# A change to a kernel

A Trainium2 kernel in raw Bass. Each change is traced through the code before it is run; then its result is given, and at the end why.

## The inputs

From the reference program:

~~~python
D_MODEL = 2048
BATCH = 1
SEQ = 256
DEPTH = 1
D_MIX = D_MODEL
D_LRU = D_MIX // 2
D_RET = D_MIX - D_LRU
LRU_BLOCKS = 8
LRU_BLOCK_W = D_LRU // LRU_BLOCKS
CONV_W = 4
LRU_C = 8.0
RET_HEADS = 8
RET_HD = D_RET // RET_HEADS
CHUNK = 128
ROPE_BASE = 10000.0
D_FF = ((8 * D_MODEL + 3 * 256 - 1) // (3 * 256)) * 256
EPS = 1e-6
SPLITS = (D_LRU, 2 * D_LRU, 2 * D_LRU + D_RET, 2 * D_LRU + 2 * D_RET, 2 * D_LRU + 3 * D_RET)
D_IN = 2 * D_LRU + 4 * D_RET
GRID_W = 64
CTX_LEN = 256
D_SGU = D_MODEL // 4
SGU_HEADS = 4
SGU_HD = D_SGU // SGU_HEADS
SGU_CHUNK = 128
D_MLSTM = D_MODEL // 2
MLSTM_HEADS = 4
MLSTM_HD = D_MLSTM // MLSTM_HEADS
MLSTM_CHUNK = 128
QK_CONV = 3
D_POOL = D_MODEL // 4
POOL_WINDOWS = (2, 4, 8, 16)
POOL_GC = D_POOL // len(POOL_WINDOWS)
N_GATES = 2 * 2 * MLSTM_HEADS
OFF_U = 0
OFF_V = OFF_U + D_SGU
OFF_P = OFF_V + D_SGU
OFF_Q = OFF_P + D_POOL
OFF_O = OFF_Q + D_MLSTM
OFF_K = OFF_O + D_MLSTM
OFF_VM = OFF_K + D_MLSTM
OFF_G = OFF_VM + D_MLSTM
def setup_inputs(seed=0):
    out = dict(first_inputs(seed))
    for name, value in second_inputs(seed + 1).items():
        if name != "x":
            out[name + "_2"] = value
    return out
def setup_inputs(seed=0):
    import zlib
    import numpy as np
    out = dict(_drawn_inputs(seed))
    spreads = {}
    factors = {'ln1_w': 2.794,
     'conv_b': 3.105,
     'gate_a_b': 64.0,
     'gate_x_b': 55.733,
     'ret_gn_w': 6.287,
     'ln2_w': 3.99,
     'final_norm_w': 2.784,
     'ctx_2': 4.078,
     'c_ctx_2': 4.571,
     'ada_b_2': 2.953,
     'norm_mix_2': 4.089,
     'norm_ffn_2': 18.908,
     'sgu_norm_2': 8.0,
     'sgu_b_2': 4.675,
     'mlstm_norm_2': 42.419,
     'pool_scale_2': 3.384,
     'qk_conv_2': 3.285}
    for name, (base, spread) in spreads.items():
        noise = np.random.default_rng([zlib.crc32(name.encode()), seed]).standard_normal(out[name].shape)
        drawn = base * np.exp(spread * noise) if base else spread * noise
        out[name] = __import__('jax').numpy.asarray(drawn.astype(out[name].dtype))
    for name, factor in factors.items():
        out[name] = (out[name] * factor).astype(out[name].dtype)
    return out
~~~

## The kernel

This version passes the check below. Parts that the changes do not touch are left out, as marked.

~~~python
# ... lines 1 to 5 stand in the diff
ALU = mybir.AluOpType
ACT = mybir.ActivationFunctionType
AX = mybir.AxisListType
F32 = mybir.dt.float32
F32R = mybir.dt.float32r
U32 = mybir.dt.uint32
I32 = mybir.dt.int32
P = 128
NB = 2
T = NB * P
D = 2048
KT = D // P
EPS = 1e-6
CW = 512
CK = 4
CPT = KT // CK
# ... lines 22 to 40 left out
GRID_W = 64
MH = 4
MD = 256
# ... lines 44 to 62 left out
GROUPS = 4
# ... lines 64 to 69 left out
OUT_TILES = D // CW
# ... lines 71 to 105 left out
S_OUT2 = S_IN2 + W2_TILES * CPT
S_WQ = S_OUT2 + OUT_TILES * CPT
NCH = S_WQ + OUT_TILES * CPT
# ... lines 109 to 113 left out
Q_OUT2 = Q_IN2 + W2_TILES
Q_WQ = Q_OUT2 + OUT_TILES
# ... lines 116 to 124 left out
def pause(slots):
    for _ in range(slots):
        yield
def clock(now):
    at = [now]
    def until(slot):
        while at[0] < slot:
            at[0] += 1
            yield
    return until
# ... lines 135 to 144 left out
def lin(const, i=None, step=0):
    return const if i is None else i * step + const
def build(nc, a, out):
    with ExitStack() as ctx:
        sems = {}
        def sem(name):
            if name not in sems:
                sems[name] = ctx.enter_context(nc.semaphore(name))
            return sems[name]
# ... lines 154 to 172 left out
        def view(name, where, off, shape, dt=F32):
            return nc.alloc_sbuf_tensor_at(name, [P] + shape, dt, offset=arena_at + 4 * (region[where] + off))
        ident = view("ident", "ident", 0, [P])
        cols = view("cols", "cols", 0, [512])
        modt = view("modt", "modt", 0, [6 * KT, 2])
        X = view("X", "X", 0, [NB, D])
        UH = view("UH", "UH", 0, [KT, T], F32R)
        UL = view("UL", "UL", 0, [KT, T], F32R)
# ... lines 181 to 185 left out
        ACC = [bank[0:2], bank[2:4]]
        DB = bank[4:8]
        ALLB = DB + bank[0:4]
        small_at = [0]
        def tiny(name, shape, dt=F32):
            n = int(np.prod(shape))
            v = view(name, "small", small_at[0], shape, dt)
            small_at[0] += -(-n // 8) * 8
            assert small_at[0] <= 512
            return v
        def col(name, j=0, n=1, rows=P):
            o, w = COL[name]
            assert j + n <= w
            return cols[0:rows, o + j:o + j + n]
        ss = tiny("ss", [NB])
        ms = tiny("ms", [NB])
        rms = tiny("rms", [NB])
        rinv = tiny("rinv", [NB])
        x_rms = tiny("x_rms", [NB])
        sc_mix = tiny("sc_mix", [2, KT])
# ... lines 206 to 211 stand in the diff
        raw_landed = [sem(f"raw_landed{s}") for s in range(SLOTS_W)]
        ada_landed = [sem(f"ada_landed{s}") for s in range(ADA_SLOTS)]
        hi_ready, lo_ready, split_used = sem("hi_ready"), sem("lo_ready"), sem("split_used")
        acc_free_act, acc_free_dve = sem("acc_free_act"), sem("acc_free_dve")
# ... lines 216 to 222 stand in the diff
        rope = view("rope", "C", C1["rope"], [NB, 2, P // 2])
        lru_x = view("lru_x", "TMP", 0, [LB, T + CONV_W - 1])
# ... lines 225 to 268 left out
        XN2 = view("XN2", "P", 0, [NB, D])
# ... lines 270 to 280 left out
        gb1 = view("gb1", "TMP", 0, [D])
        gb2 = view("gb2", "TMP", D, [D])
        g_tmp = view("g_tmp", "MISC", 0, [NB, CW])
        sc_row = view("sc_row", "P", 4096, [D])
        sh_row = view("sh_row", "P", 6144, [D])
# ... lines 286 to 347 left out
        norm_sq = [(XN[:, 0, :], XN[:, 1, :]), (ada_out[:, :], ff_sq[:, :])] + [(ada_out[:, :], ctx_sq[:, :])] + [(XN[:, 0, :], XN[:, 1, :])] * 2 + \
                  [(XN2[:, 0, :], XN2[:, 1, :])]
        xn_made = [0, 0, 0, 1, 1, 2]
        O_LAST = S_OUT + (OUT_TILES - 1) * CPT
        C_LAST = S_CTX + (CTX_TILES - 1) * CPT
        def span(n):
            return slice(n * P, (n + 1) * P)
# ... lines 355 to 357 left out
        def last_of(x, d, n):
            t = (n + 1) * P - 1 if d == 0 else n * P
# ... lines 360 to 365 stand in the diff
            def load_chunk(c, s):
                sp.dma_start(raw[:, s, :], a["wstream"][c]).then_inc(raw_landed[s], 16)
            def load_x(r):
                w = slice(r * CW, (r + 1) * CW)
                sp.dma_start(X[:, :, w], a["x"].rearrange("o (b p) d -> p (o b) d", p=P)[:, :, w]).then_inc(x_landed[r], 16)
            load_x(0)
            sp.dma_start(ident[:, :], a["ident"]).then_inc(sem("ident_landed"), 16)
# ... lines 373 to 377 left out
            with sp.Fori(1, NCH // SLOTS_W) as i:
                for s in range(SLOTS_W):
                    sp.wait_ge(split_used, lin(s + 1 - SLOTS_W, i, SLOTS_W))
# ... lines 381 to 386 left out
        def _(pool):
# ... lines 388 to 411 left out
            with pool.Fori(0, ADA_LOOPS) as i:
                for m in range(9):
# ... lines 414 to 417 left out
                    pool.wait_ge(sem("ada_dots"), lin(used, i, len(ADA_STEP)))
                    load_ada(lin(C_STEP + m, i, 9), ada_slot(C_STEP + m))
# ... lines 420 to 424 left out
                pool.wait_ge(sem("ada_dots"), used)
                load_ada(C_END + m, ada_slot(C_END + m))
# ... lines 427 to 434 stand in the diff
                    if table == "u_tab" and s % GSTEP == 0:
                        pool.wait_ge(sem("idx_ready"), b * GROUPS + s // GSTEP + 1)
                        pool.sem_inc(sem("gathers"), 1)
                    if q < GATH:
                        pool.wait_ge(split_used, NCH - SLOTS_W + ROW_CHUNK[q])
                    else:
                        pool.wait_ge(*row_free(q - GATH))
                    pool.sem_inc(sem("gathers"), 1)
# ... lines 443 to 447 left out
        def _(pe):
            def products(n, banks, k0, nk, i, per, ah, al, blocks=NB, first=True, last=True):
                pe.wait_ge(lo_ready, lin(n + 1, i, per))
# ... lines 451 to 462 left out
            def tile(n, q, par, i=None, per=0, qper=0, work=iter(()), ready=None):
                pe.wait_ge(acc_free_act, lin(q + 1, i, qper))
                pe.wait_ge(acc_free_dve, lin(q + 1, i, qper))
                for m in range(CPT):
                    if ready is not None:
                        pe.wait_ge(*ready(m))
                    products(n + m, ACC[par], m * CK, CK, i, per, UH, UL, first=m == 0, last=m == CPT - 1)
                    next(work, None)
            def u_parts(call, least):
                return lambda m: (sem("u_ready"), KT * call + CK * max(m + 1, least))
            def linear_among(n0, q0, t0, tiles, work, ready=None):
                for t in range(t0, tiles):
# ... lines 475 to 486 stand in the diff
                        wait(j)
# ... lines 488 to 504 stand in the diff
                turn_part(r, X, bank[2 * r:2 * r + 2])
            def latents():
# ... lines 507 to 511 left out
            linear_among(S_IN, Q_IN, 0, W_IN_HEAD, latents(), ready=u_parts(0, 1))
            qT, kT = half(0), half(1)
            def kept(tiles):
                pe.wait_ge(acc_free_act, Q_IN + tiles + 2)
                pe.wait_ge(acc_free_dve, Q_IN + tiles + 2)
# ... lines 517 to 587 left out
                    pe.wait_ge(sem("u_ready"), KT + CK * (r - 1))
# ... lines 589 to 612 left out
                            pe.wait_ge(sem("u_ready"), KT + CK * (k + 1))
# ... lines 614 to 639 left out
                pe.wait_ge(sem("xn_ready"), NB * (xn_made[2] + 1))
# ... lines 641 to 646 left out
                pe.wait_ge(sem("u_ready"), KT * 2 + CK)
# ... lines 648 to 716 left out
                pe.wait_ge(sem("xn_ready"), NB * (xn_made[4] + 1))
# ... lines 718 to 720 left out
                        pe.wait_ge(sem("u_ready"), KT * 3 + CK * (r - 1))
# ... lines 722 to 727 left out
                pe.wait_ge(sem("u_ready"), KT * 4)
# ... lines 729 to 801 left out
            for step, d, n in L.steps:
                def weights(h):
                    pe.matmul(DB[h % 2][:, 0:P], ident[0:MH, h:h + 1].to_broadcast([MH, P]), L.b[:, d, span(n)], start=True,
                              stop=False)
                    pe.matmul(DB[h % 2][:, 0:P], ident[:, :], mask[:, d, :], start=False, stop=True).then_inc(
                        sem("arg_ps"), 1)
                weights(0)
                for h in range(MH):
# ... lines 810 to 813 left out
                    if x + h >= 2:
                        pe.wait_ge(sem("h_ready"), x + h - 1)
# ... lines 816 to 823 left out
                if step == 0:
                    pe.wait_ge(sem("h_ready"), x)
                    update(L, n)
# ... lines 827 to 857 stand in the diff
                    for b in range(NB):
                        for hp in range(2 * GH):
# ... lines 860 to 867 stand in the diff
                    if s == SHARE - 1:
                        pe.wait_ge(sem("row_used"), consumed(2 * b * SLOTS + SLOTS - 1))
                    pe.wait_ge(*row_landed(q))
                    pe.wait_ge(sem("diag_ready"), n + 1)
                    for c in range(D // CW):
                        mm = pe.matmul(bank[c], diag[:, n % 2, :], row(q)[:, c * CW:(c + 1) * CW], start=s == SHARE - 1,
# ... lines 874 to 876 left out
        def _(act):
            seq = Chain(act, "act_chain")
            def hi(n, i=None, per=0):
                if i is None and n >= NCH:
                    return
                act.wait_ge(raw_landed[n % SLOTS_W], lin(16 * (n // SLOTS_W + 1), i, 16 * per // SLOTS_W))
                act.activation(WH[:, n % SLOTS_W, :], raw[:, n % SLOTS_W, :], ACT.Copy).then_inc(hi_ready, 1)
            def tile(n, evacuate, i=None, per=0, work=iter(())):
                for m in range(CPT):
                    hi(n + LEAD + m, i, per)
# ... lines 887 to 900 stand in the diff
                for _ in work:
                    pass
            def to(dst, width):
                def evacuate(par, t):
                    act.activation(dst(t), ACC[par][0][:, 0:width], ACT.Copy).then_inc(acc_free_act, 1)
                return evacuate
            def nothing(par, t):
                act.sem_inc(acc_free_act, 1)
            def norm_rows(call):
                x, xn = norm_of[call]
                act.wait_ge(sem("norm_begins"), call + 1)
                act.activation(norm_sq[call][1], x[:, 1, :], ACT.Square, accum_out=ss[:, 1:2]).then_inc(sem("ss_ready"), 1)
                act.wait_ge(sem("ms_ready"), call + 1)
                act.activation(rms[:, :], ms[:, :], ACT.Sqrt).then_inc(sem("rms_ready"), 1)
# ... lines 915 to 933 stand in the diff
                    if used:
                        act.wait_ge(split_used, used)
                    for m in range(2):
                        k = CK * r + 2 * j + m
                        act.activation(UH[:, k, :], banks[j][:, m * T:(m + 1) * T], ACT.Copy, scale=scale(k)).then_inc(
                            sem("uh_ready"), 1)
            def turned_part(r, call, banks, scale, bias, used):
                for j in range(2):
                    act.wait_ge(sem("xn_turned"), 8 * call + 2 * r + j + 1)
                    if j == 0:
                        act.wait_ge(split_used, used)
                    for m in range(2):
                        k = CK * r + 2 * j + m
                        src = banks[j][:, m * T:(m + 1) * T]
                        seq.mark(act.activation(UH[:, k, :], src, ACT.Identity, scale=scale(k), bias=bias(k)))
                    seq.sync()
                    for m in range(2):
                        k = CK * r + 2 * j + m
                        src = banks[j][:, m * T:(m + 1) * T]
                        act.activation(src, src, ACT.Identity, scale=scale(k), bias=bias(k)).then_inc(sem("uh_ready"), 1)
# ... lines 954 to 981 left out
            def sigmoids(name, dst, w):
                for b in range(LB):
                    act.wait_ge(sem("lru_gate_ps"), w + b // 2 * 2 + 2)
                    act.activation(dst(b), DB[b // 2][:, (b % 2) * T:(b % 2 + 1) * T], ACT.Sigmoid,
                                   bias=col(name, b)).then_inc(sem("lru_act"), 1)
# ... lines 987 to 992 left out
            def ret_scaled(part, banks):
                act.wait_ge(split_used, S_IN + W_IN_TILES * CPT - 1 + part)
                for j in range(2):
                    act.wait_ge(sem("tokens_turned"), 16 + 2 * part + j + 1)
                    for m in range(2):
                        h = 4 * part + 2 * j + m
                        act.activation(UH[:, LB + h, :], banks[j][:, m * T:(m + 1) * T], ACT.Copy,
                                       scale=col("gnw", h)).then_inc(sem("ret_yh_ready"), 1)
# ... lines 1001 to 1129 left out
            def keys_back(S, banks):
                if S.lat:
                    act.wait_ge(sem("v1_ready"), 1)
                for j in range(4):
                    act.wait_ge(sem("k_back"), 4 * S.s + j + 1)
                    act.activation(S.k_tok(j // 2, (j % 2) * CW, CW), banks[j][:, :], ACT.Copy,
                                   scale=float(MD) ** -0.5).then_inc(sem("k_tok_ready"), 1)
# ... lines 1137 to 1143 left out
            def gate_rows(S):
                act.wait_ge(sem("row_max"), S.s + 1)
                for d in range(2):
                    for n in range(NB):
                        seq.mark(act.activation(S.wk[:, d, span(n)], S.A[:, d, span(n)], ACT.Exp,
                                                  bias=n_ml[0:MH, d, n:n + 1]))
                seq.mark(act.activation(dcy[0:MH, :, :], dcy[0:MH, :, :], ACT.Exp))
                if S.lat:
                    for step, d, n in S.steps:
                        seq.mark(act.activation(S.lf[:, d, span(n)], S.M[:, d, span(n)], ACT.Exp, scale=-1.0,
                                                  bias=m_st[0:MH, d, NB + step:NB + step + 1]))
# ... lines 1155 to 1158 left out
            def to_kv(par, t):
                src = ACC[par][0][:, :]
# ... lines 1161 to 1191 left out
            def mixers():
# ... lines 1193 to 1202 left out
                for g in range(len(PW)):
                    act.wait_ge(sem("pool_y_ps"), g // 2 * 2 + 2)
                    act.activation(pool_y[:, g, :], DB[2 + g // 2][:, (g % 2) * T:(g % 2 + 1) * T], ACT.Copy,
                                   scale=col("pscale", g)).then_inc(sem("pool_y_kept"), 1)
# ... lines 1207 to 1234 left out
            for step, d, n in L.steps:
                def weights(h):
                    act.wait_ge(sem("arg_ps"), x + h + 1)
                    if x + h >= 2:
                        act.wait_ge(sem("num_ps"), x + h - 1)
                    act.activation(wb[:, h % 2, :], DB[h % 2][:, 0:P], ACT.Exp, bias=co[:, 0, d, n, h:h + 1]).then_inc(
                        sem("w_exp"), 1)
                weights(0)
                for h in range(MH):
# ... lines 1244 to 1246 left out
                    if x + h >= 2:
                        act.wait_ge(sem("h_ready"), x + h - 1)
                    act.activation(ml_t[:, h % 2, :], ACC[h % 2][1][:, 0:VA], ACT.Copy,
                                   scale=co[:, 2, d, n, h:h + 1]).then_inc(sem("inter_ready"), 1)
                x += MH
            act.activation(P2[:, :, O_O:O_O + D_ML], P2[:, :, O_O:O_O + D_ML], ACT.Sigmoid).then_inc(sem("ml_gate"), 1)
            for g in range(len(PW)):
                act.activation(UH[:, 12 + g, :], pool_y[:, g, :], ACT.Copy).then_inc(sem("yh2_ready"), 1)
            for k in range(4):
                act.activation(UH[:, k, :], sgu_t[:, k, :], ACT.Copy).then_inc(sem("yh2_ready"), 1)
            act.wait_ge(sem("ml_ms"), 1)
            act.activation(l_ms[1][:, :], l_ms[0][:, :], ACT.Sqrt).then_inc(sem("ml_root"), 1)
            for j in range(4):
                act.wait_ge(sem("ml_turned"), j + 1)
                for m in range(2):
# ... lines 1262 to 1296 stand in the diff
            act.wait_ge(sem("key_s_ready"), NB * OUT_TILES)
            act.activation(xn_ps, XN2[:, 0, :], ACT.Copy).then_inc(sem("xn_ps_ready"), 1)
            act.dma_start(nfin[:, :], a["nfin"].partition_broadcast(P)).then_inc(sem("nfin_landed"), 16)
            def gates(b):
                act.wait_ge(sem("idx_ready"), GROUPS * (b + 1))
# ... lines 1302 to 1306 left out
            def diagonals(b):
                act.wait_ge(sem("w_ready"), 2 * (b + 1))
                for s in range(SHARE - 1, SLOTS, SHARE):
                    n = b * (SLOTS // SHARE) + s // SHARE
                    if n >= 2:
                        act.wait_ge(split_used, NCH + n - 1)
# ... lines 1313 to 1315 left out
                act.wait_ge(sem("ms_ready"), NORMS + b + 1)
                act.activation(rms[:, b:b + 1], ms[:, b:b + 1], ACT.Sqrt).then_inc(sem("rms_ready"), 1)
# ... lines 1318 to 1328 left out
        def _(dve):
            link = Chain(dve, "dve_chain")
            def lo(n, i=None, per=0):
                if i is None and n >= NCH:
                    return
                dve.wait_ge(hi_ready, lin(n + 1, i, per))
                dve.tensor_tensor(WL[:, n % SLOTS_W, :], raw[:, n % SLOTS_W, :], WH[:, n % SLOTS_W, :].bitcast(F32),
                                  ALU.subtract).then_inc(lo_ready, 1)
            def tile(n, evacuate, i=None, per=0, work=iter(())):
                for m in range(CPT):
                    lo(n + LEAD + m, i, per)
# ... lines 1340 to 1353 stand in the diff
                for _ in work:
                    pass
            def to(dst, width):
                def evacuate(par, t):
                    dve.tensor_copy(dst(t), ACC[par][1][:, 0:width]).then_inc(acc_free_dve, 1)
                return evacuate
            def add_to_x(par, t):
                for b in range(NB):
                    x = X[:, b, bass.ds(t * CW, CW)]
                    ins = dve.tensor_tensor(x, ACC[par][b][:, :], x, ALU.add)
                ins.then_inc(acc_free_dve, 1)
            def norm_rows(call):
                x, xn = norm_of[call]
                dve.sem_inc(sem("norm_begins"), 1)
                link(dve.tensor_tensor_reduce(norm_sq[call][0], x[:, 0, :], x[:, 0, :], 1.0, 0.0, ALU.mult, ALU.add, ss[:, 0:1]))
                dve.wait_ge(sem("ss_ready"), call + 1)
                dve.tensor_scalar(ms[:, :], ss[:, :], 1.0 / D, EPS, ALU.mult, ALU.add).then_inc(sem("ms_ready"), 1)
                dve.wait_ge(sem("rms_ready"), call + 1)
                dve.reciprocal(rinv[:, :], rms[:, :]).then_inc(sem("rinv_ready"), 1)
                dve.wait_ge(sem("rinv_ready"), call + 1)
                if xn is not None:
                    dve.tensor_scalar(xn[:, 0, :], x[:, 0, :], rinv[:, 0:1], None, ALU.mult).then_inc(sem("xn_ready"), 1)
            def scaled_part(r, call, banks, scale):
                for j in range(2):
                    dve.wait_ge(sem("uh_ready"), KT * call + CK * r + 2 * j + 2)
                    for m in range(2):
                        k = CK * r + 2 * j + m
                        dve.scalar_tensor_tensor(UL[:, k, :], banks[j][:, m * T:(m + 1) * T], scale(k),
                                                 UH[:, k, :].bitcast(F32), ALU.mult, ALU.subtract).then_inc(sem("u_ready"), 1)
            def turned_part(r, call, banks):
                for j in range(2):
                    dve.wait_ge(sem("uh_ready"), KT * call + CK * r + 2 * j + 2)
                    for m in range(2):
# ... lines 1387 to 1405 stand in the diff
            for r in range(LEAD):
                latents_scaled(r)
                dve.sem_inc(acc_free_dve, 1)
                lo(r)
            def to_pin(par, t):
                c = slice(W1_COL[t], W1_COL[t] + CW)
                if t >= W1_G:
                    dve.sem_inc(acc_free_dve, 1)
# ... lines 1414 to 1416 left out
                dve.tensor_scalar(Pin[:, 1, c], ACC[par][1][:, :], rinv[:, 1:2], None, ALU.mult).then_inc(acc_free_dve, 1)
# ... lines 1418 to 1422 left out
                dve.wait_ge(sem("rinv_ready"), 1)
# ... lines 1424 to 1464 left out
            def squares(n):
                link(dve.tensor_tensor(ret_sq[:, :, :], ret_o(n), ret_o(n), ALU.mult))
                link(dve.tensor_reduce(gn[0][:, n * HEADS:(n + 1) * HEADS], ret_sq[:, :, :], AX.X, ALU.add))
# ... lines 1468 to 1614 left out
                dve.wait_ge(sem("rinv_ready"), 2)
# ... lines 1616 to 1639 left out
            def step(kinds, n, i=None, tile=0, plan=(), chunk0=0, dots0=0, work=iter(())):
                m = dict.fromkeys(kinds, 0)
                for p, kind in enumerate(kinds):
# ... lines 1643 to 1647 left out
                    if kind == "u" and m[kind] == CPT:
                        dve.wait_ge(split_used, lin(n + p + 1, i, len(FF_STEP)))
# ... lines 1650 to 1655 left out
            with dve.Fori(0, ADA_LOOPS) as i:
# ... lines 1657 to 1659 left out
            def ctx_rows():
                yield from pause(8)
                modulation(ADA_DOTS, 4 + 2 * ADA_LOOPS, 0, 0, 8, 2 + 6 * ADA_LOOPS)
                for r in range(2):
                    link(dve.scalar_tensor_tensor(sc_mix[:, r, :], modt[:, KT:2 * KT, r], 1.0, col("nmix", 0, KT), ALU.add,
# ... lines 1665 to 1670 stand in the diff
            dve.wait_ge(sem("ctx_landed"), 16)
            norm_rows(2)
            CTX_BANKS = (ACC[1], ACC[0], ACC[1], DB[0:2])
            def ctx_turned():
                yield
                for r in range(4):
                    turned_part(r, 2, CTX_BANKS[r])
# ... lines 1678 to 1682 left out
            dve.wait_ge(sem("down_added"), 2 + FT * OUT_TILES)
# ... lines 1684 to 1702 left out
            def gate_rows(S):
# ... lines 1704 to 1722 left out
                for step, d, n in S.steps:
# ... lines 1724 to 1726 left out
                    last = last_of(S.M, d, n)
# ... lines 1728 to 1785 left out
            def to_kv(par, t):
                src = ACC[par][1][:, :]
# ... lines 1788 to 1796 left out
                dve.wait_ge(sem("rinv_ready"), 4)
# ... lines 1798 to 1812 left out
                dve.wait_ge(sem("xn_ready"), NB * (xn_made[4] + 1))
# ... lines 1814 to 1884 left out
            for step, d, n in L.steps:
                def weights(h):
                    dve.wait_ge(sem("w_exp"), x + h + 1)
                    dve.tensor_tensor(wb[:, h % 2, :], wb[:, h % 2, :], sc_t[:, h, n, :], ALU.mult).then_inc(sem("w_ready"), 1)
# ... lines 1889 to 1903 left out
                    ins.then_inc(sem("h_ready"), 1)
                x += MH
                dve.wait_ge(sem("h_ready"), x)
# ... lines 1907 to 1925 left out
            for g in range(len(PW)):
                dve.wait_ge(sem("yh2_ready"), g + 1)
                dve.tensor_tensor(UL[:, 12 + g, :], pool_y[:, g, :], UH[:, 12 + g, :].bitcast(F32), ALU.subtract).then_inc(
                    sem("y2_ready"), 1)
            for k in range(4):
                dve.wait_ge(sem("yh2_ready"), 4 + k + 1)
                dve.tensor_tensor(UL[:, k, :], sgu_t[:, k, :], UH[:, k, :].bitcast(F32), ALU.subtract).then_inc(
                    sem("y2_ready"), 1)
            for b in range(MB):
                dve.wait_ge(sem("yh2_ready"), 8 + b // 2 * 2 + 2)
                dve.scalar_tensor_tensor(UL[:, 4 + b, :], DB[b // 2][:, (b % 2) * T:(b % 2 + 1) * T], col("mlnorm", b),
                                         UH[:, 4 + b, :].bitcast(F32), ALU.mult, ALU.subtract).then_inc(sem("y2_ready"), 1)
            def add_gated(par, t):
                for b in range(NB):
                    ins = dve.tensor_tensor(g_tmp[:, b, :], ACC[par][b][:, :], gb1[:, bass.ds(t * CW, CW)], ALU.mult)
                ins.then_inc(sem("gated"), 1)
                dve.wait_ge(sem("gated"), t + 1)
                for b in range(NB):
# ... lines 1944 to 1953 stand in the diff
                dve.tensor_copy(q_tok[:, t % 2, 1, :], ACC[par][1][:, :]).then_inc(acc_free_dve, 1)
            def top16(values, keep, pos):
                for r in range(2):
                    w = slice(8 * r, 8 * r + 8)
# ... lines 1958 to 1967 left out
            def choose(b, g):
# ... lines 1969 to 1983 left out
                for s in range(2):
# ... lines 1985 to 1987 left out
                    link(dve.tensor_tensor(hots, cols[:, o:o + TOPK].unsqueeze(1).to_broadcast([P, GSTEP, TOPK]),
                                           pick_f[:, :].unsqueeze(2).to_broadcast([P, GSTEP, TOPK]), ALU.is_equal))
                    link(dve.tensor_tensor(hot[:, :, :, :], hot[:, :, :, :], of[:, :, s, :].unsqueeze(2).to_broadcast(full),
                                           ALU.mult))
                    link(dve.tensor_reduce(exp_f[s][:, :], hots, AX.X, ALU.add))
                    yield
                link(dve.scalar_tensor_tensor(pick_f[:, :], exp_f[0][:, :], float(NKEY), exp_f[1][:, :], ALU.mult, ALU.add))
                mine = slice(GSTEP * g, GSTEP * (g + 1))
                w = gate_w[:, b, mine].rearrange("p (h k) -> p h k", k=TOPK)
                link(dve.tensor_tensor(w, best_v[:, :, :], best_v[:, :, 0:1].to_broadcast([P, GH, TOPK]), ALU.subtract))
                dve.tensor_copy(idx[:, b, mine], pick_f[:, :]).then_inc(sem("idx_ready"), 1)
            def choices(which):
# ... lines 2000 to 2015 stand in the diff
                dve.wait_ge(sem("slots_ready"), 3 * b + 1)
                w = gate_w[:, b, :].rearrange("p (h k) -> p h k", k=TOPK)
                z = soft[:, b * PH:(b + 1) * PH]
                link(dve.tensor_reduce(z, w, AX.X, ALU.add))
                link(dve.reciprocal(z, z))
                link(dve.tensor_tensor(w, w, z.unsqueeze(2).to_broadcast([P, PH, TOPK]), ALU.mult))
                yield
            def weighted(b, part):
                dve.wait_ge(sem("slots_ready"), 3 * b + 2 + part)
                s = slice(0, GELU_AT) if part == 0 else slice(GELU_AT, SLOTS)
                dve.tensor_tensor(gate_w[:, b, s], gate_w[:, b, s], dots[:, b, s], ALU.mult).then_inc(sem("w_ready"), 1)
            def first_table(b, work, every):
                dve.wait_ge(sem("xn_ps_ready"), b + 1)
                for s in range(SLOTS):
                    q = 2 * b * SLOTS + s
                    landed(q)
                    r = row(q)
                    dve.tensor_tensor_reduce(r, r, xn_ps, 1.0, 0.0, ALU.mult, ALU.add, dots[:, b, s:s + 1]).then_inc(
                        sem("row_used"), 1)
                    if s % every == every - 1:
                        next(work, None)
                    if s == GELU_AT + 4:
                        for _ in work:
                            pass
                        weighted(b, 0)
                weighted(b, 1)
                dve.wait_ge(sem("w_ready"), 2 * (b + 1))
            def second_table(b, work):
# ... lines 2044 to 2059 left out
                dve.wait_ge(split_used, NCH + (b + 1) * (SLOTS // SHARE))
                link(dve.tensor_tensor(gated_v[:, 0, :], xn_ps, gb2[:, :], ALU.mult))
                dve.sem_inc(acc_free_dve, 1)
                link(dve.tensor_tensor(gated_v[:, 1, :], v_ps, gb2[:, :], ALU.mult))
            def finish(b):
                x = X[:, b, :]
# ... lines 2066 to 2068 left out
                link(dve.tensor_tensor_reduce(gated_v[:, 0, :], x, x, 1.0, 0.0, ALU.mult, ALU.add, ss[:, b:b + 1]))
                dve.tensor_scalar(ms[:, b:b + 1], ss[:, b:b + 1], 1.0 / D, EPS, ALU.mult, ALU.add).then_inc(sem("ms_ready"), 1)
                yield
                dve.wait_ge(sem("rms_ready"), NORMS + b + 1)
                link(dve.reciprocal(rinv[:, b:b + 1], rms[:, b:b + 1]))
                dve.wait_ge(sem("nfin_landed"), 16)
# ... lines 2075 to 2081 stand in the diff
            for _ in finish(1):
                pass
def tables():
# ... lines 2085 to 2095 left out
    rows = T // GRID_W
# ... lines 2097 to 2131 left out
        for kind in FF_FIRST if i == 0 else FF_STEP if i < FT else FF_LAST:
# ... lines 2133 to 2176 left out
~~~

## The check

Each version is built for the chip and then run in the instruction-level simulator with its race detector on. The run must end, and the outputs must be finite and agree with the reference within bounds. A version can fail by a data race, a semaphore race, a deadlock, NaN or inf, wrong values, a read of memory that it has not written, or a refusal by the build. The simulator fills memory that was never written with NaN and refuses most reads of bytes that still belong to an earlier tile.

## Change 1, to the kernel above

~~~diff
--- before.py
+++ after.py
@@ -1,5 +1,5 @@
 from contextlib import ExitStack
-from itertools import chain
+from itertools import chain, islice
 import numpy as np
 import concourse.bass as bass
 from concourse import mybir
@@ -206,6 +206,7 @@
         sc_ffn = tiny("sc_ffn", [KT])
         ada_sum = tiny("ada_sum", [len(ADA_STEP)])
         lam_t = [tiny(f"lam_t{i}", [LB]) for i in range(5)]
+        ss_part = tiny("ss_part", [NB, OUT_TILES])
         p_col = tiny("p_col", [LB])
         n_col = tiny("n_col", [LB])
         gn = [tiny(f"gn{i}", [NB * HEADS]) for i in range(3)]
@@ -216,7 +217,6 @@
         x_landed = [sem(f"x_landed{r}") for r in range(X_PARTS)]
         Pin = view("Pin", "P", 0, [NB, 6144])
         XN = view("XN", "TMP", 0, [NB, D])
-        mod_tmp = view("mod_tmp", "MISC", 0, [2, T])
         wa = view("wa", "C", C1["wa"], [LB, P])
         wx = view("wx", "C", C1["wx"], [LB, P])
         decay = view("decay", "C", C1["decay"], [HEADS, P])
@@ -360,6 +360,7 @@
             return x[:, d, t:t + 1]
         def hdim(x):
             return x[:, :].unsqueeze(2)
+        mod_rows = nc.dram_tensor("mod_rows", [4, D], F32, kind="Internal").ap()
         block = ctx.enter_context(nc.Block())
         @block.sync
         def _(sp):
@@ -427,8 +428,21 @@
             pool.wait_ge(sem("ada_dots"), ADA_DOTS)
             pool.dma_start(ctx_x[:, :, :], a["ctx"].rearrange("o (b p) d -> p (o b) d", p=P)).then_inc(
                 sem("ctx_landed"), 16)
+            for r, source in enumerate((modt[:, 2 * KT:3 * KT, 0], modt[:, 5 * KT:6 * KT, 0], sc_ffn[:, :],
+                                        modt[:, 3 * KT:4 * KT, 0])):
+                if r == 0:
+                    pool.wait_ge(sem("mod_done"), 1)
+                pool.dma_start(mod_rows[r, :].rearrange("(k p) -> p k", p=P), source,
+                               allow_slow_non_contiguous=True).then_inc(sem("rows_stored"), 16)
             pool.wait_ge(sem("ctx_done"), 1)
             pool.dma_start(sgu_n[:, :], a["sgu_n"].partition_broadcast(P)).then_inc(sem("ctx_landed"), 16)
+            pool.wait_ge(sem("rows_stored"), 16 * 4)
+            pool.wait_ge(sem("h_ready"), NB * 2 * MH)
+            for r, made in enumerate((gb1, gb2)):
+                pool.dma_start(made[:, :], mod_rows[r, :].partition_broadcast(P)).then_inc(sem("rows_loaded"), 16)
+            pool.wait_ge(sem("y2_ready"), KT)
+            for r, made in enumerate((sc_row, sh_row)):
+                pool.dma_start(made[:, :], mod_rows[2 + r, :].partition_broadcast(P)).then_inc(sem("rows_loaded"), 16)
             for p, (table, b) in enumerate((("u_tab", 0), ("v_tab", 0), ("u_tab", 1), ("v_tab", 1))):
                 for s in range(SLOTS):
                     q = p * SLOTS + s
@@ -475,12 +489,6 @@
                     tile(n0 + CPT * t, q0 + t, (q0 + t) % 2, work=work, ready=ready if t == t0 else None)
                 for _ in work:
                     pass
-            def linear(n0, q0, tiles):
-                with pe.Fori(0, tiles // 2) as i:
-                    for par in range(2):
-                        tile(n0 + CPT * par, q0 + par, (q0 + par) % 2, i, 2 * CPT, 2)
-                if tiles % 2:
-                    tile(n0 + CPT * (tiles - 1), q0 + tiles - 1, (q0 + tiles - 1) % 2)
             def turn(src, banks, name, wait=None, per_bank=4):
                 for j, bk in enumerate(banks):
                     if wait:
@@ -488,17 +496,12 @@
                     for m in range(per_bank):
                         mm = pe.transpose(bk[:, m * P:(m + 1) * P], src(j, m), ident[:, :])
                     mm.then_inc(sem(name), 1)
-            def norm_turned(rows, call, xn):
-                pe.wait_ge(sem("xn_ready"), NB * (xn_made[rows] + 1))
-                turn(lambda j, m: xn[:, m % 2, (2 * j + m // 2) * P:(2 * j + m // 2 + 1) * P], ALLB, "xn_turned")
             def turn_part(r, x, banks):
                 for j in range(2):
                     for m in range(4):
                         k = CK * r + 2 * j + m // 2
                         mm = pe.transpose(banks[j][:, m * P:(m + 1) * P], x[:, m % 2, k * P:(k + 1) * P], ident[:, :])
                     mm.then_inc(sem("xn_turned"), 1)
-            def u_ready(call):
-                pe.wait_ge(sem("u_ready"), KT * (call + 1))
             pe.wait_ge(sem("ident_landed"), 16)
             def latents_turned(r):
                 pe.wait_ge(x_landed[r], 16)
@@ -827,31 +830,24 @@
                     updated()
             pe.wait_ge(sem("ml_y_ready"), 1)
             turn(lambda j, m: P2[:, m % 2, O_K + (2 * j + m // 2) * P:O_K + (2 * j + m // 2 + 1) * P], DB, "ml_turned")
-            def spread(column):
-                for j in range(4):
-                    for m in range(4):
-                        mm = pe.matmul(DB[j][:, m * P:(m + 1) * P], column(4 * j + m).to_broadcast([P, P]), ident[:, :],
-                                       start=True, stop=True)
-                    mm.then_inc(sem("spread_ps"), 1)
             pe.wait_ge(sem("y2_ready"), KT)
-            spread(lambda k: modt[:, 2 * KT + k, 0:1])
-            pe.wait_ge(sem("spread_ready"), 4)
-            spread(lambda k: modt[:, 5 * KT + k, 0:1])
-            linear(S_OUT2, Q_OUT2, OUT_TILES)
-            pe.wait_ge(sem("spread_ready"), 8)
-            norm_turned(5, 4, XN2)
-            u_ready(4)
-            spread(lambda k: sc_ffn[:, k:k + 1])
-            pe.wait_ge(sem("spread_ready"), 12)
-            spread(lambda k: modt[:, 3 * KT + k, 0:1])
+            linear_among(S_OUT2, Q_OUT2, 0, OUT_TILES, iter(()))
+            def queries_turned(r):
+                pe.wait_ge(sem("xn_ready"), NB * xn_made[5] + r + 1)
+                if r >= 2:
+                    pe.wait_ge(sem("u_ready"), KT * 4 + CK * (r - 1))
+                turn_part(r, XN2, DB[2 * (r % 2):2 * (r % 2) + 2])
             def queries():
-                pe.wait_ge(sem("spread_ready"), 16)
-                yield from pause(5)
+                until = clock(0)
+                for r in range(2, CPT):
+                    queries_turned(r)
+                    yield from until(r - 1)
                 for t in range(OUT_TILES):
+                    yield from until(CPT * (t + 1))
                     pe.wait_ge(acc_free_act, Q_WQ + t + 3)
                     pe.wait_ge(acc_free_dve, Q_WQ + t + 3)
                     turn(lambda j, m: q_tok[:, t % 2, m % 2, (2 * j + m // 2) * P:(2 * j + m // 2 + 1) * P], DB[0:2], "pq_turned")
-                    yield from pause(2)
+                    yield from until(CPT * (t + 1) + 1)
                     pe.wait_ge(sem("q_t_ready"), 2 * (t + 1))
                     if t:
                         pe.wait_ge(sem("key_s_ready"), 2 * t)
@@ -860,8 +856,9 @@
                             mm = pe.matmul(DB[2 + b][:, hp * NKEY:(hp + 1) * NKEY], q_t[:, t % 2, hp, span(b)],
                                            keys[:, hp % 2, :], start=True, stop=True)
                         mm.then_inc(sem("key_ps"), 1)
-                    yield from pause(2)
-            linear_among(S_WQ, Q_WQ, 0, OUT_TILES, queries())
+            queries_turned(0)
+            queries_turned(1)
+            linear_among(S_WQ, Q_WQ, 0, OUT_TILES, queries(), ready=u_parts(4, 1))
             for b in range(NB):
                 for s in range(SHARE - 1, SLOTS, SHARE):
                     q, n = (2 * b + 1) * SLOTS + s, b * (SLOTS // SHARE) + s // SHARE
@@ -887,14 +884,6 @@
                     next(work, None)
                 act.wait_ge(split_used, lin(n + CPT, i, per))
                 evacuate()
-            def linear(n0, q0, tiles, evacuate):
-                pairs = tiles // 2
-                last = n0 + tiles * CPT == NCH
-                with act.Fori(0, pairs - last) as i:
-                    for par in range(2):
-                        tile(n0 + CPT * par, lambda: evacuate((q0 + par) % 2, lin(par, i, 2)), i, 2 * CPT)
-                for t in range(2 * (pairs - last), tiles):
-                    tile(n0 + CPT * t, lambda: evacuate((q0 + t) % 2, t))
             def linear_among(n0, q0, t0, tiles, evacuate, work):
                 for t in range(t0, tiles):
                     tile(n0 + CPT * t, lambda: evacuate((q0 + t) % 2, t), work=work)
@@ -915,19 +904,6 @@
                 act.wait_ge(sem("rinv_ready"), call + 1)
                 if xn is not None:
                     act.activation(xn[:, 1, :], x[:, 1, :], ACT.Copy, scale=rinv[:, 1:2]).then_inc(sem("xn_ready"), 1)
-            def norm_turned(rows, call, scale, bias=None, normed=False):
-                if not normed:
-                    norm_rows(rows)
-                for j in range(8):
-                    act.wait_ge(sem("xn_turned"), 8 * call + j + 1)
-                    for m in range(2):
-                        k = 2 * j + m
-                        src = ALLB[j][:, m * T:(m + 1) * T]
-                        if bias is None:
-                            ins = act.activation(UH[:, k, :], src, ACT.Copy, scale=scale(k))
-                        else:
-                            ins = act.activation(UH[:, k, :], src, ACT.Identity, scale=scale(k), bias=bias(k))
-                        ins.then_inc(sem("uh_ready"), 1)
             def scaled_part(r, call, banks, scale, used=0):
                 for j in range(2):
                     act.wait_ge(sem("xn_turned"), 8 * call + 2 * r + j + 1)
@@ -1262,35 +1238,43 @@
                     b = 2 * j + m
                     act.activation(UH[:, 4 + b, :], DB[j][:, m * T:(m + 1) * T], ACT.Copy, scale=col("mlnorm", b)).then_inc(
                         sem("yh2_ready"), 1)
-            def spread(q, dst):
-                for j in range(4):
-                    act.wait_ge(sem("spread_ps"), 4 * q + j + 1)
-                    act.activation(dst[:, j * CW:(j + 1) * CW], DB[j][:, :], ACT.Copy).then_inc(sem("spread_ready"), 1)
-            spread(0, gb1)
-            spread(1, gb2)
-            linear(S_OUT2, Q_OUT2, OUT_TILES, nothing)
-            norm_turned(5, 4, lambda k: sc_ffn[:, k:k + 1], lambda k: modt[:, 3 * KT + k, 0:1])
-            act.wait_ge(sem("u_ready"), KT * 5)
-            spread(2, sc_row)
-            spread(3, sh_row)
+            def squares():
+                until = clock(0)
+                for t in range(OUT_TILES):
+                    yield from until(CPT * (t + 1) + 2)
+                    w = slice(t * CW, (t + 1) * CW)
+                    act.wait_ge(acc_free_dve, Q_OUT2 + t + 3)
+                    act.activation(XN2[:, 1, w], X[:, 1, w], ACT.Square, accum_out=ss_part[:, 1, t:t + 1]).then_inc(
+                        sem("ss_ready"), 1)
+            linear_among(S_OUT2, Q_OUT2, 0, OUT_TILES, nothing, squares())
+            act.wait_ge(sem("ms_ready"), 6)
+            act.activation(rms[:, :], ms[:, :], ACT.Sqrt).then_inc(sem("rms_ready"), 1)
+            def queries_part(r):
+                turned_part(r, 4, DB[2 * (r % 2):2 * (r % 2) + 2], lambda k: sc_ffn[:, k:k + 1], lambda k: modt[:, 3 * KT + k, 0:1],
+                            S_WQ)
+            queries_part(0)
+            queries_part(1)
             def to_q(par, t):
                 if t >= 2:
                     act.wait_ge(sem("pq_turned"), 2 * (t - 1))
                 act.activation(q_tok[:, t % 2, 0, :], ACC[par][0][:, :], ACT.Copy).then_inc(acc_free_act, 1)
             def queries():
-                yield from pause(6)
+                until = clock(0)
+                for r in range(2, CPT):
+                    queries_part(r)
+                    yield from until(r - 1)
                 for t in range(OUT_TILES):
+                    yield from until(CPT * (t + 1) + 1)
                     for j in range(2):
                         act.wait_ge(sem("pq_turned"), 2 * t + j + 1)
                         act.activation(q_t[:, t % 2, 2 * j:2 * j + 2, :], DB[j][:, :].rearrange("p (b t) -> p b t", t=T),
                                        ACT.Copy).then_inc(sem("q_t_ready"), 1)
-                    yield from pause(2)
+                    yield from until(CPT * (t + 1) + 2)
                     for b in range(NB):
                         act.wait_ge(sem("key_ps"), NB * t + b + 1)
                         act.activation(key_s[b][:, 2 * GH * t:2 * GH * (t + 1), :],
                                        DB[2 + b][:, :].rearrange("p (b t) -> p b t", t=NKEY), ACT.Copy).then_inc(
                             sem("key_s_ready"), 1)
-                    yield from pause(2)
             linear_among(S_WQ, Q_WQ, 0, OUT_TILES, to_q, queries())
             act.wait_ge(sem("xn2_ready"), 1)
             act.wait_ge(acc_free_dve, Q_WQ + OUT_TILES + 2)
@@ -1340,14 +1324,6 @@
                     next(work, None)
                 dve.wait_ge(split_used, lin(n + CPT, i, per))
                 evacuate()
-            def linear(n0, q0, tiles, evacuate):
-                pairs = tiles // 2
-                last = n0 + tiles * CPT == NCH
-                with dve.Fori(0, pairs - last) as i:
-                    for par in range(2):
-                        tile(n0 + CPT * par, lambda: evacuate((q0 + par) % 2, lin(par, i, 2)), i, 2 * CPT)
-                for t in range(2 * (pairs - last), tiles):
-                    tile(n0 + CPT * t, lambda: evacuate((q0 + t) % 2, t))
             def linear_among(n0, q0, t0, tiles, evacuate, work):
                 for t in range(t0, tiles):
                     tile(n0 + CPT * t, lambda: evacuate((q0 + t) % 2, t), work=work)
@@ -1387,19 +1363,6 @@
                         k = CK * r + 2 * j + m
                         dve.tensor_tensor(UL[:, k, :], banks[j][:, m * T:(m + 1) * T], UH[:, k, :].bitcast(F32),
                                           ALU.subtract).then_inc(sem("u_ready"), 1)
-            def norm_turned(rows, call, scale, bias=None, normed=False):
-                if not normed:
-                    norm_rows(rows)
-                for k in range(KT):
-                    src = ALLB[k // 2][:, (k % 2) * T:(k % 2 + 1) * T]
-                    dve.wait_ge(sem("uh_ready"), KT * call + k // 2 * 2 + 2)
-                    if bias is None:
-                        ins = dve.scalar_tensor_tensor(UL[:, k, :], src, scale(k), UH[:, k, :].bitcast(F32), ALU.mult,
-                                                       ALU.subtract)
-                    else:
-                        link(dve.tensor_scalar(mod_tmp[:, k % 2, :], src, scale(k), bias(k), ALU.mult, ALU.add))
-                        ins = dve.tensor_tensor(UL[:, k, :], mod_tmp[:, k % 2, :], UH[:, k, :].bitcast(F32), ALU.subtract)
-                    ins.then_inc(sem("u_ready"), 1)
             dve.wait_ge(sem("cols_landed"), 16)
             def latents_scaled(r):
                 scaled_part(r, 0, bank[2 * r:2 * r + 2], lambda k: col("ln1", k))
@@ -1665,6 +1628,7 @@
                                                   ALU.mult))
                 link(dve.scalar_tensor_tensor(sc_ffn[:, :], modt[:, 4 * KT:5 * KT, 0], 1.0, col("nffn", 0, KT), ALU.add,
                                               ALU.mult))
+                dve.sem_inc(sem("mod_done"), 1)
                 yield
             step(FF_STEP, S_END, tile=FT - 1, plan=ADA_END, chunk0=C_END, dots0=D_END, work=ctx_rows())
             turned(nth=FT - 1)
@@ -1944,10 +1908,27 @@
                     x = X[:, b, bass.ds(t * CW, CW)]
                     ins = dve.scalar_tensor_tensor(x, x, x_rms[:, b:b + 1], g_tmp[:, b, :], ALU.mult, ALU.add)
                 ins.then_inc(acc_free_dve, 1)
-            dve.wait_ge(sem("spread_ready"), 8)
-            linear(S_OUT2, Q_OUT2, OUT_TILES, add_gated)
-            dve.wait_ge(acc_free_dve, Q_WQ + 2)
-            norm_turned(5, 4, lambda k: sc_ffn[:, k:k + 1], lambda k: modt[:, 3 * KT + k, 0:1])
+                dve.wait_ge(acc_free_dve, Q_OUT2 + t + 3)
+                x = X[:, 0, t * CW:(t + 1) * CW]
+                link(dve.tensor_tensor_reduce(XN2[:, 0, t * CW:(t + 1) * CW], x, x, 1.0, 0.0, ALU.mult, ALU.add,
+                                              ss_part[:, 0, t:t + 1]))
+            dve.wait_ge(sem("rows_loaded"), 16 * 2)
+            linear_among(S_OUT2, Q_OUT2, 0, OUT_TILES, add_gated, iter(()))
+            dve.wait_ge(sem("ss_ready"), 5 + OUT_TILES)
+            link(dve.tensor_reduce(ss[:, :], ss_part[:, :, :], AX.X, ALU.add))
+            dve.tensor_scalar(ms[:, :], ss[:, :], 1.0 / D, EPS, ALU.mult, ALU.add).then_inc(sem("ms_ready"), 1)
+            dve.wait_ge(sem("rms_ready"), 6)
+            dve.reciprocal(rinv[:, :], rms[:, :]).then_inc(sem("rinv_ready"), 1)
+            dve.wait_ge(sem("rinv_ready"), 6)
+            for r in range(CPT):
+                w = slice(r * CW, (r + 1) * CW)
+                for b in range(NB):
+                    ins = dve.tensor_scalar(XN2[:, b, w], X[:, b, w], rinv[:, b:b + 1], None, ALU.mult)
+                ins.then_inc(sem("xn_ready"), 1)
+            def queries_part(r):
+                turned_part(r, 4, DB[2 * (r % 2):2 * (r % 2) + 2])
+            queries_part(0)
+            queries_part(1)
             def to_q(par, t):
                 if t >= 2:
                     dve.wait_ge(sem("pq_turned"), 2 * (t - 1))
@@ -2000,16 +1981,23 @@
                 for b, g in which:
                     yield from choose(b, g)
             def early():
-                dve.wait_ge(sem("spread_ready"), 16)
+                until = clock(0)
+                for r in range(2, CPT):
+                    queries_part(r)
+                    yield from until(r - 1)
                 for b in range(NB):
+                    yield from until(2 + 2 * b)
+                    if b == 0:
+                        dve.wait_ge(sem("rows_loaded"), 16 * 4)
+                        dve.wait_ge(sem("xn_turned"), 8 * 5)
                     link(dve.tensor_tensor(XN2[:, b, :], XN2[:, b, :], sc_row[:, :], ALU.mult))
-                    yield
+                    yield from until(3 + 2 * b)
                     link(dve.tensor_tensor(XN2[:, b, :], XN2[:, b, :], sh_row[:, :], ALU.add))
-                    yield
                 dve.sem_inc(sem("xn2_ready"), 1)
-                yield from pause(5)
-                yield from choices(((0, 0), (0, 1)))
-            linear_among(S_WQ, Q_WQ, 0, OUT_TILES, to_q, early())
+                yield from until(CPT + 3)
+                yield from choices([(0, g) for g in range(GROUPS)])
+            begun = early()
+            linear_among(S_WQ, Q_WQ, 0, OUT_TILES, to_q, islice(begun, OUT_TILES * CPT))
             def landed(q):
                 dve.wait_ge(*row_landed(q))
             def weights(b):
@@ -2075,7 +2063,7 @@
                 dve.scalar_tensor_tensor(x, x, rinv[:, b:b + 1], nfin[:, :], ALU.mult, ALU.mult).then_inc(
                     sem("out_ready"), 1)
                 yield
-            first_table(0, chain(choices([(0, g) for g in range(2, GROUPS)]), weights(0)), 3)
+            first_table(0, chain(begun, weights(0)), 3)
             second_table(0, choices([(1, g) for g in range(GROUPS)]))
             first_table(1, chain(finish(0), weights(1)), 8)
             second_table(1, iter(()))
~~~

### Trace

1. The hunks, in order.
- Import of `islice`.
- New `ss_part` tiny `[2, 4]`; `mod_tmp` view removed.
- New DRAM tensor `mod_rows [4, D]`.
- Pool: four stores (`mod_done`, `rows_stored`), then loads of `gb1`, `gb2` after `h_ready` 16, then loads of `sc_row`, `sh_row` after `y2_ready` 16, all on `rows_loaded`.
- PE: `linear`, `norm_turned`, `u_ready`, `spread` removed; `queries_turned` in four parts on `DB` pairs; new slot clocks.
- ACT: `squares` per tile, `queries_part`, new clocks.
- DVE: `mod_done`, per-tile squares in `add_gated`, the split norm, `queries_part`, `early` with `begun` shared through `islice`.

2. `mod_rows` content. `modulation` and the `sc_ffn` write come before `dve.sem_inc(sem("mod_done"), 1)`, and the `sc_ffn` write goes through `link`. The body of `modulation` is left out. Only the r == 0 store waits, but the other three follow it on the same issuer. Reading back needs all four stores: `rows_stored` >= 64 equals 4 × 16, so no partial sum meets it. The DRAM read after write is ordered.

3. Do the stores delay the context? The `ctx_x` DMA is issued before the `mod_done` wait, and DVE posts `mod_done` before `dve.wait_ge(sem("ctx_landed"), 16)`. No cycle forms.

4. Loads of `gb1`/`gb2` into TMP 0..4095. The wait is `h_ready` >= 2·2·4 = 16, the last head of the last step if `x` begins at 0. Whether another TMP tenant is still read between there and `y2_ready` depends on views and DVE lines that are left out; nothing is concluded.

5. Loads of `sc_row`/`sh_row` into P 4096..8191. `y2_ready` 16 follows the `ml_turned` transposes through `yh2_ready`, so those P2 reads are finished.

6. `rows_loaded` counts. DMA 1 is `gb1` (+16), DMA 2 `gb2` (+16), DMA 3 `sc_row` (+16), DMA 4 `sh_row` (+16). DVE waits first for `16 * 2`, later for `16 * 4`. Can 32 be met by something other than DMAs 1 and 2? Before issuing DMA 3, Pool waits only `pool.wait_ge(sem("y2_ready"), KT)`. DVE makes the sixteenth `y2_ready` increment and only then reaches `dve.wait_ge(sem("rows_loaded"), 16 * 2)`. So DMAs 3 and 4 can be in flight while that wait is pending, and Pool never waits for DMAs 1 and 2.

7. Does the shared Pool queue order the counts? The Trainium skill's page on DMA says that sixteen engines finish independently, and that two DMAs in flight on one semaphore let the later one's early completions fill the earlier one's count; it asks for a semaphore per in-flight slot. With engines 0–7 through all four DMAs and engines 8–15 through none, the count is 32 while half of `gb1` and `gb2` is missing. The wait does not identify its increments. By contrast, `sgu_n` on `ctx_landed` is issued only after `ctx_done`, and `ada_landed` has one semaphore per slot.

8. Does another wait cover it? `add_gated` reads `gb1` straight after the wait of 32. `early` waits for 64 only in the next linear, after those reads. The gap between `h_ready` 16 and `y2_ready` 16 makes a wrong value unlikely in practice, but time is no order.

9. `squares` on ACT. `until(6)` with t=0 lets its body run on the seventh `next`, tile 1, m=2. It waits `acc_free_dve` Q_OUT2+3, the value after tile 0, consistent with the closing wait Q_WQ+OUT_TILES+2. DVE evacuates tile 0 without needing ACT's later chunks. t=3 (slot 18) falls in the drain. `ss_ready` is 5 + 4 = 9 and DVE waits for 9, so ACT's scratch writes to `XN2[:, 1]` end before the normalized rows are written.

10. Norm counters. `ms_ready` 6, `rms_ready` 6 and `rinv_ready` 6 each follow five earlier calls. `xn_made[5]` is 2, so part r waits for 4+r+1, and DVE increments once per part on its last instruction. `[P,2,4]` reduces to `[P,2]`: legal shapes.

11. Turning. Parts 0 and 1 fill DB 0–1 and 2–3 after `y2_ready`. Part 2 waits `u_ready` 64+4, part 3 64+8, which free their pairs. Products m=0..3 wait 68, 72, 76, 80. PE turns part 2 after m=0, part 3 after m=1; ACT and DVE handle them on their first and second `next`. `turned_part` waits `split_used` S_WQ before overwriting UH. No cycle appears.

12. Queries. Slot 4 on PE is the fifth `next`, in tile 1, when `u_ready` 80 has passed, so all four DB banks are free. ACT uses slots 5 and 6, PE slots 4 and 5; each waits only on earlier slots.

13. `early`. The XN2 scaling begins on the third `next`, after `xn_turned` 40, which PE reaches after m=1. Choices start at the eighth `next`, giving nine resumes before `islice` stops at 16. `first_table` then needs `idx_ready` 1 from DVE itself. The printed part of `choose` yields twice; lines 1969 to 1983 are left out, so no deadlock can be claimed. `begun` is continued, not restarted, by `chain`.

14. Weighing. The printed lines bear one fault: `rows_loaded` >= 32 can be satisfied by increments of four DMAs, with no wait separating the pairs. It is structural, present on every schedule for an order-based detector, though one that treats a queue's completions as FIFO would let it pass. The forecast is a semaphore race at that wait; the unseen TMP tenants and `choose` yields are lesser risks.

Verdict before the run: it fails with a semaphore race (chance of passing: 36 in 100).

### Result

The version failed with a semaphore race.

~~~text
SemaphoreRace: Pool (I-408) increments semaphore 131:rows_loaded from 32 to 48 and is not ordered after DVE (I-12459)'s wait for it >= 32, which can be met by Pool (I-405) (incremented it to 16), Pool (I-406) (incremented it to 32) and also by Pool (I-406) (incremented it to 32) and this update: on hardware the wait may pass after either.
~~~

## Trying a fix

Steps 6 and 7 found it. I-405 and I-406 are the `gb1` and `gb2` loads, I-408 the `sc_row` load (32 to 48), and I-12459 the wait for `16 * 2`. Pool can order the later pair after both earlier completions; one wait on the same semaphore supplies that.

~~~diff
--- before.py
+++ after.py
@@ -441,4 +441,5 @@
             for r, made in enumerate((gb1, gb2)):
                 pool.dma_start(made[:, :], mod_rows[r, :].partition_broadcast(P)).then_inc(sem("rows_loaded"), 16)
+            pool.wait_ge(sem("rows_loaded"), 16 * 2)
             pool.wait_ge(sem("y2_ready"), KT)
             for r, made in enumerate((sc_row, sh_row)):
~~~

Only the `gb1` and `gb2` loads can bring `rows_loaded` to 32 now, so the `sc_row` and `sh_row` increments come after those that DVE's wait counts. The later wait for 64 takes all four. The new wait needs nothing that Pool issues later, so it adds no cycle. What remains is a fault hidden so far: an unseen TMP tenant under `gb1`, or the left-out yields of `choose` against the order of the gathers. Chance of passing: 77 in 100.

The patched version passed the check.

The run confirms that ordering Pool's third load after the first two completions ends the reported race, and no second fault showed; the patched version was not run on a chip. It cures the fault. The price is the overlap of the two pairs of loads, which a semaphore for `sc_row` and `sh_row` alone would have kept. That the message's numbers belong to those particular loads is likely, read from program order. Nothing tested the removed code or the new clocks alone.

## Why change 1 failed

An increment that a `>=` wait does not count, but that can fill the count of one that it counts, must be ordered after that wait, or after the increments that it counts. The race report applies this rule. The Trainium skill's page on DMA gives the ground: engines finish independently, so a later DMA's increments can fill an earlier one's count. By that page a chip could be harmed too, with stale `gb1` bytes; how often is not run.

Before the change no DMA filled `gb1` and `gb2`. ACT copied them from PSUM and raised `spread_ready` itself, one copy after another, and DVE waited for 8.

The trace in hindsight. The forecast before the run was right. Steps 6 and 7 decided it, and step 7's arithmetic holds, 8 engines × 4 DMAs = 32.

Step 8 is loose: `add_gated` "reads `gb1` straight after the wait of 32", but `tile` first runs four `lo` calls and waits on `split_used`. Those waits do not cover the loads, so the conclusion stands.

Step 12's "each waits only on earlier slots" is false for PE: in slot 5 it waits for `q_t_ready`, which ACT raises in its own slot 5. ACT's slot 5 waits only for PE's slot 4, so no cycle follows.

Step 5's "those P2 reads are finished" holds for the `ml_turned` transposes, but whether anything else still uses those bytes rests on left-out lines, as do step 4's open TMP question and step 13's count of `choose` yields. The patched version keeps that code, so the check raised nothing against those three doubts.

To carry over. When a change puts several DMAs on one semaphore and a consumer waits for a partial total, check that the next DMA on it is ordered after the completions that the total counts, or after the consumer's wait for it. A wait on another semaphore that the consumer raises before it waits for the total gives neither order.
